# A change to a kernel

A Trainium2 kernel in raw Bass. Each change is traced through the code before it is run; then its result is given, and at the end why.

## The inputs

From the reference program:

~~~python
D_MODEL = 2048
BATCH = 1
SEQ = 256
DEPTH = 1
N_HEADS_MLA = 8
Q_LORA = 512
KV_LORA = 256
MLA_NOPE = 128
MLA_ROPE = 64
MLA_V = 128
MLA_QK = MLA_NOPE + MLA_ROPE
DIL_GROUPS = ((128, 1), (512, 4), (2048, 16))
N_DIL_GROUPS = len(DIL_GROUPS)
N_HEADS_DIL = 8
DIL_HEAD = 128
DIL_ROT = DIL_HEAD // 4
ROPE_THETA = 500000.0
D_FF = 5632
PLE_DIM = 256
EPS = 1e-6
Q_BLOCK = 128
NEG = -1e30
OFF_CQ = 0
OFF_CKV = OFF_CQ + Q_LORA
OFF_KR = OFF_CKV + KV_LORA
OFF_DIL = OFF_KR + MLA_ROPE
DIL_QKV = N_DIL_GROUPS * 3 * N_HEADS_DIL * DIL_HEAD
OFF_GATE = OFF_DIL + DIL_QKV
N_BRANCH = 2
D_IN = OFF_GATE + N_BRANCH * D_MODEL
kernel_name = "hybrid_mla_dilated_gated_macaron"
_drawn_inputs = setup_inputs
def setup_inputs(seed: int = 0) -> dict:
    key = jax.random.key(seed)
    ks = jax.random.split(key, 32)
    f32 = jnp.float32
    def nrm(k, shape, fan):
        return jax.random.normal(k, shape, f32) * fan ** -0.5
    def gain(k, shape):
        return 1.0 + 0.1 * jax.random.normal(k, shape, f32)
    Dp = DEPTH
    return {
        "x": jax.random.normal(ks[0], (BATCH, SEQ, D_MODEL), f32),
        "p": jax.random.normal(ks[1], (DEPTH, BATCH, SEQ, PLE_DIM), f32),
        "positions": jnp.arange(SEQ, dtype=jnp.int32)[None, :]
        + jax.random.randint(ks[2], (BATCH, 1), 0, 4096, dtype=jnp.int32),
        "g_ffn1": gain(ks[3], (Dp, D_MODEL)),
        "w1_gate": nrm(ks[4], (Dp, D_MODEL, D_FF), D_MODEL),
        "w1_up": nrm(ks[5], (Dp, D_MODEL, D_FF), D_MODEL),
        "w1_down": nrm(ks[6], (Dp, D_FF, D_MODEL), D_FF),
        "g_mix": gain(ks[7], (Dp, D_MODEL)),
        "w_in": nrm(ks[8], (Dp, D_MODEL, D_IN), D_MODEL),
        "g_cq": gain(ks[9], (Dp, Q_LORA)),
        "w_uq": nrm(ks[10], (Dp, Q_LORA, N_HEADS_MLA * MLA_QK), Q_LORA),
        "g_ckv": gain(ks[11], (Dp, KV_LORA)),
        "w_ukv": nrm(ks[12], (Dp, KV_LORA, N_HEADS_MLA * (MLA_NOPE + MLA_V)), KV_LORA),
        "g_q_mla": gain(ks[13], (Dp, MLA_QK)),
        "g_k_mla": gain(ks[14], (Dp, MLA_QK)),
        "g_q_dil": gain(ks[15], (Dp, N_DIL_GROUPS, DIL_HEAD)),
        "g_k_dil": gain(ks[16], (Dp, N_DIL_GROUPS, DIL_HEAD)),
        "w_br_mla": nrm(ks[17], (Dp, N_HEADS_MLA * MLA_V, D_MODEL), N_HEADS_MLA * MLA_V),
        "w_br_dil": nrm(ks[18], (Dp, N_HEADS_DIL * DIL_HEAD, D_MODEL), N_HEADS_DIL * DIL_HEAD),
        "w_o": nrm(ks[19], (Dp, D_MODEL, D_MODEL), D_MODEL),
        "g_ffn2": gain(ks[20], (Dp, D_MODEL)),
        "w2_gate": nrm(ks[21], (Dp, D_MODEL, D_FF), D_MODEL),
        "w2_up": nrm(ks[22], (Dp, D_MODEL, D_FF), D_MODEL),
        "w2_down": nrm(ks[23], (Dp, D_FF, D_MODEL), D_FF),
        "g_ple": gain(ks[24], (Dp, D_MODEL)),
        "w_ple_gate": nrm(ks[25], (Dp, D_MODEL, D_MODEL), D_MODEL),
        "w_ple_proj": nrm(ks[26], (Dp, PLE_DIM, D_MODEL), PLE_DIM),
    }
def setup_inputs(seed=0):
    import zlib
    import numpy as np
    out = dict(_drawn_inputs(seed))
    spreads = {}
    factors = {'g_cq': 6.361,
     'g_ckv': 4.235,
     'g_q_mla': 6.081,
     'g_k_mla': 6.695,
     'g_q_dil': 6.84,
     'g_k_dil': 7.211,
     'g_ple': 37.093,
     'g_ffn2': 3.411}
    for name, (base, spread) in spreads.items():
        noise = np.random.default_rng([zlib.crc32(name.encode()), seed]).standard_normal(out[name].shape)
        drawn = base * np.exp(spread * noise) if base else spread * noise
        out[name] = __import__('jax').numpy.asarray(drawn.astype(out[name].dtype))
    for name, factor in factors.items():
        out[name] = (out[name] * factor).astype(out[name].dtype)
    return out
~~~

## The kernel

This version passes the check below. Parts that the changes do not touch are left out, as marked.

~~~python
from contextlib import ExitStack
import concourse.bass as bass
from concourse import mybir
ALU = mybir.AluOpType
ACT = mybir.ActivationFunctionType
AX_X = mybir.AxisListType.X
F32 = mybir.dt.float32
F32R = mybir.dt.float32r
BF16 = mybir.dt.bfloat16
I32 = mybir.dt.int32
U16 = mybir.dt.uint16
ds = bass.ds
P = 128
BANK = 512
SLOTS = 4
# ... lines 16 to 36 left out
def hybrid_layer(nc, out, x, p, positions, g_ffn1, w1_gate, w1_up, w1_down, g_mix, w_in, g_cq, w_uq,
# ... lines 38 to 40 left out
    _, S, D = x.shape
    FF = w1_gate.shape[2]
    PLE = p.shape[3]
    LQ, LKV = g_cq.shape[1], g_ckv.shape[1]
    QK = g_q_mla.shape[1]
    GROUPS, HD = g_q_dil.shape[1:]
    NOPE = HD
# ... lines 48 to 53 left out
    T, KD, KF = S // P, D // P, FF // P
# ... lines 55 to 58 left out
    FFN_TURNS, FFN_BODY = FF // BANK, 2 * KD // 2
    MERGE_TURNS, MERGE_BODY = D // BANK, 2 * (KD // 2 + H // 2)
    counts = [FFN_TURNS * FFN_BODY, 2 * KF, KD, KD, 2 * (LQ // P), 2 * (LKV // P),
              KD, 2 * GROUPS * KD, KD, MERGE_TURNS * MERGE_BODY, 2 * KD,
              FFN_TURNS * FFN_BODY, 2 * KF, 2 * (KD + PLE // P)]
# ... lines 64 to 66 left out
    DOWN_ORDER = (0, 1, 2, 11, 3, 4, 16, 5, 17, 6, 18, 7, 19, 8, 20, 9, 21, 10, 12, 13, 14, 15)
    DOWN_PAIRS = (11, 16, 17, 18, 19, 20, 21)
    LAST_FAST = 2 * DOWN_ORDER.index(DOWN_PAIRS[-1])
    OUT_PAIRS = (2, 4)
    EARLY_CHUNKS = 8
    assert sorted(DOWN_ORDER) == list(range(KF // 2))
    assert all(n % SLOTS == 0 for n in counts)
    with ExitStack() as ctx:
# ... lines 75 to 78 left out
        ps = ctx.enter_context(nc.psum_tensor("ps", [P, 8, BANK], F32))
# ... lines 80 to 115 left out
        aTh, aTl = at("aTh", 0, [P, KF, S], F32R), at("aTl", 44 * KB, [P, KF, S], F32R)
        aR = at("aR", 44 * KB, [P, KF, S])
# ... lines 118 to 124 left out
        for q in range(len(DOWN_PAIRS)):
# ... lines 126 to 182 left out
        unit_done, first_hi = sem("unit_done"), sem("first_hi")
# ... lines 184 to 193 left out
        forms_raw, forms_hi, forms_ready, sums_ready, TH_ready, TL_ready, fast_done, p1_out, g1_free, ends_ready, ups_out, a_forms_raw, a_forms_hi, a_forms_ready, g1_out = (
            sem(n) for n in ("forms_raw", "forms_hi", "forms_ready", "sums_ready", "TH_ready", "TL_ready", "fast_done",
                             "p1_out", "g1_free", "ends_ready", "ups_out", "a_forms_raw", "a_forms_hi", "a_forms_ready", "g1_out"))
        planes_ready, planes_in = sem("planes_ready"), sem("planes_in")
        res_ready = sem("res_ready")
# ... lines 199 to 211 left out
            sem(n) for n in ("gate_out", "msig_ready", "mprod_ready", "m_sum", "m_planes_ready", "m_planes_in",
                             "m_raw", "mh_ready", "m_ready"))
        out_forms_raw, out_forms_hi, out_forms_ready = (
            sem(n) for n in ("out_forms_raw", "out_forms_hi", "out_forms_ready"))
        m_forms_raw, m_forms_hi, m_forms_ready, m_p1_out, m_g1_free, m_ends = (
            sem(n) for n in ("m_forms_raw", "m_forms_hi", "m_forms_ready", "m_p1_out", "m_g1_free", "m_ends"))
        p_turned, p_hi, p_lo, psig_ready, psig_used, last_done, last_used, out_ready, out_done = (
            sem(n) for n in ("p_turned", "p_hi", "p_lo", "psig_ready", "psig_used", "last_done", "last_used",
                             "out_ready", "out_done"))
        dve_step = sem("dve_step")
        ssq = small[:, 0:4]
        var, dev, inv, nwt = (small[:, 4 + 2 * j:6 + 2 * j] for j in range(4))
        css, cvar, cdev, cinv, cnwt = (small[:, 12 + 4 * j:16 + 4 * j] for j in range(5))
        mss, mvar, mdev, minv, mnwt = (small[:, 32 + 32 * j:64 + 32 * j] for j in range(5))
        dss, dvar, ddev, dinv, dnwt = (small[:, 32 + 32 * j:48 + 32 * j] for j in range(5))
        s_max, s_bias, s_sum, s_inv = (small[:, 192 + 16 * j:208 + 16 * j] for j in range(4))
        kss_m = small[:, 10:12]
        FAST_TURNS, FAST_PAIRS = range(1, FFN_TURNS - 1), (1, 3, 5)
        def fast(n):
            m, v = divmod(n, FFN_BODY)
            return n < FFN_TURNS * FFN_BODY and m in FAST_TURNS and v // 2 in FAST_PAIRS
        TURN_FASTS = len(FAST_TURNS) * len(FAST_PAIRS)
        FFN_FASTS = TURN_FASTS + 2 * len(DOWN_PAIRS)
        MERGE_PAIRS, GATES = (2, 4, 6), 2 * (KD // 2)
        OUT_FASTS = FFN_FASTS + (MERGE_TURNS - 1) * len(MERGE_PAIRS)
        FASTS = OUT_FASTS + 2 * len(OUT_PAIRS)
        def fasts(f, m, index=0):
            return f * FASTS + (m - 1) * len(FAST_PAIRS) + index
        def fast_merge(n):
            i, v = divmod(n - U_MERGE, MERGE_BODY)
            return 1 <= i < MERGE_TURNS and v < GATES and v // 2 in MERGE_PAIRS
        def fasts_merge(n):
            i, v = divmod(n - U_MERGE, MERGE_BODY)
            return FFN_FASTS + (i - 1) * len(MERGE_PAIRS) + MERGE_PAIRS.index(v // 2)
        def place_in(K, i):
            return 2 * DOWN_ORDER[i // 2] + i % 2 if K == KF else i
        def fast_down(K, i):
            return i < K and (DOWN_ORDER[i // 2] in DOWN_PAIRS if K == KF else i // 2 in OUT_PAIRS)
        def last_fast(K):
            return LAST_FAST if K == KF else 2 * OUT_PAIRS[-1]
        def fasts_down(r, half, i):
            if r == 2:
                return OUT_FASTS + half * len(OUT_PAIRS) + OUT_PAIRS.index(i // 2)
            return (r // 2) * FASTS + TURN_FASTS + half * len(DOWN_PAIRS) + DOWN_PAIRS.index(DOWN_ORDER[i // 2])
        def down_forms(r, c):
            return [(r // 2 * len(DOWN_PAIRS) + q, q, p) for q, p in enumerate(DOWN_PAIRS) if p // 2 == c]
        CHUNK_HIGHS = (4, 5, 6, 8, 9, 10, 12, 13)
        LATE_FORMS, LATE_HIGHS, LATE_RESTS = (0, 6, 14), (2, 8, 16), (5, 10, 18)
        def left_blocks(K, k):
            if K == KF:
                return {39: (0,), 40: (1, 2), 41: (3,)}.get(k, ())
            return {10: (0,), 11: (1,), 12: (2,), 13: (3,)}.get(k, ())
        def left_steps(K):
            return (18, 26, 35, 36) if K == KF else (2, 5, 8, 9)
        def down_done(r, p):
            return fasts_down(r, 1, 2 * DOWN_ORDER.index(p)) + 1
        def free_bank(m):
            return 0 if m % 2 else 4
        items = [(h, t) for h in range(H) for t in range(T)]
        LAST = [(0, 0, BANK, 4), (0, BANK, UNIT, 5), (1, 0, BANK, 6), (1, BANK, BANK + S, 7), (1, BANK + S, UNIT, 0)]
        PAIRS = [r * KD // 2 + (NG // 2 if r >= 2 else 0) for r in range(4)]
        C_PAIRS = PAIRS[1] + KD // 2
        def turned_by_pe(pairs):
            return pairs - sum(min(max(pairs - PAIRS[r], 0), KD // 4) for r in range(1, 4))
        block = ctx.enter_context(nc.Block())
        @block.sync
        def _(sp):
            def wide(n, j, w, k, c0, width=UNIT, waits=1):
                sp.wait_ge(lo_ready, n + waits - SLOTS)
                sp.dma_start(raw[:, j % SLOTS, 0:width], w[0, k * P:(k + 1) * P, ds(c0, width)])\
                  .then_inc(raw_in[j % SLOTS], 16)
            def square(n, j, w, k, c0, waits=1):
                if waits and not (isinstance(n, int) and n < SLOTS):
                    sp.wait_ge(lo_ready, n + waits - SLOTS)
# ... lines 286 to 320 left out
                for m in range(FFN_TURNS):
                    for v in range(FFN_BODY):
                        if f == 0 and m == 0 and v == 1:
                            load_x(0, S, BANK)
                        if f == 0 and m == 0 and v in (2, 3, 4):
                            load_x(v - 1)
                        if f == 0 and m == 0 and v == 4:
                            load_gains()
                        if f == 0 and m == 1 and v == 0:
                            load_tables()
                        if m and v == (FFN_BODY - 3 if m in FAST_TURNS else 10):
                            sp.wait_ge(planes_ready, f * FFN_TURNS + m)
                            turn_planes(planes, planes_in)
                        n = m * FFN_BODY + v
                        p, w = (v // 2, (w_gate, w_up)[v % 2]) if m in FAST_TURNS else (v % 8, (w_gate, w_up)[v // 8])
                        before = n - SLOTS
                        square(u0 + n, v, w, 2 * p, m * BANK, 2 if before >= 0 and fast(before) and before % 2 == 0 else 1)
            def down(u0, w, f):
                for half in range(2):
                    for i in range(KF):
                        if half == 0 and i == 9:
                            sp.wait_ge(planes_ready, (f + 1) * FFN_TURNS)
                            turn_planes(planes, planes_in)
                        if half == 1 and i in (26, 34):
                            turn_left(2 * f + 1, (26, 34).index(i))
                        n, k, c0 = u0 + half * KF + i, place_in(KF, i), half * UNIT
                        waits = 2 if i % 2 == 0 and i >= SLOTS and fast_down(KF, i - SLOTS) else 1
                        if fast_down(KF, i):
                            square(n, i, w, k // 2 * 2, c0 + i % 2 * BANK, waits)
                        else:
                            wide(n, i, w, k, c0, UNIT, waits)
            def turn_heads(s, t):
                sp.wait_ge(tok_apart, 2 * s + t + 1)
                sp.dma_start_transpose(tok_T[t][:, :, :, :].rearrange("p b h s -> p (b h) s"),
                                       planes_t[:, :, :].rearrange("p b c -> p (b c)")).then_inc(tok_in, 16)
            def projection(u0, c0, after=-1):
                for k in range(KD):
                    if k == 2 and after >= 1:
                        turn_heads(after - 1, 1)
                    if k == KD - 2 and after >= 0:
                        turn_heads(after, 0)
                    wide(u0 + k, k, w_in, k, c0)
            Q_COLS, K_COLS, V_COLS = (LAT + a * UNIT for a in range(3))
            load_x(0, 0, S)
            gate_up(U_GU1, w1_gate, w1_up, 0)
            down(U_DOWN1, w1_down, 0)
            for k in range(KD):
                wide(U_LAT + k, k, w_in, k, 0, LAT)
            projection(U_V0, V_COLS)
            for h in range(2):
                for k in range(LQ // P):
                    wide(U_UQ + h * (LQ // P) + k, k, w_uq, k, h * HQ, HQ)
            for h in range(2):
                for k in range(LKV // P):
# ... lines 375 to 381 left out
            for w, c0, K in ((w_in, OFF_GATE, KD), (w_in, OFF_GATE + D, KD), (w_br_mla, 0, H), (w_br_dil, 0, H)):
                for k in range(0, K, 2):
                    if j == 1:
                        turn_heads(2 * GROUPS - 1, 1)
                    square(U_MERGE + j, j, w, k, c0)
                    j += 1
            for i in range(1, MERGE_TURNS):
                for v in range(MERGE_BODY):
                    if v == 11:
                        sp.wait_ge(m_planes_ready, i)
                        turn_planes(planes_m, m_planes_in)
                    n = U_MERGE + i * MERGE_BODY + v
                    waits = 2 if fast_merge(n - SLOTS) and n % 2 == 0 else 1
                    if v < GATES:
                        square(n, v, w_in, v // 2 * 2, OFF_GATE + v % 2 * D + i * BANK, waits)
                    else:
                        square(n, v, w_br_mla if v < GATES + H // 2 else w_br_dil, (v - GATES) % (H // 2) * 2,
                               i * BANK, waits)
            for i in range(2):
                for k in range(KD):
                    if i == 0 and k == 9:
                        sp.wait_ge(m_planes_ready, MERGE_TURNS)
                        turn_planes(planes_m, m_planes_in)
                    if i == 1 and k in (10, 13):
                        turn_left(2, (10, 13).index(k))
                    n = U_WO + i * KD + k
                    waits = 2 if k % 2 == 0 and k >= SLOTS and fast_down(KD, k - SLOTS) else 1
                    if fast_down(KD, k):
                        square(n, k, w_o, k // 2 * 2, i * UNIT + k % 2 * BANK, waits)
                    else:
                        wide(n, k, w_o, k, i * UNIT, UNIT, waits)
            gate_up(U_GU2, w2_gate, w2_up, 1)
            down(U_DOWN2, w2_down, 1)
            j = 0
            for h in range(2):
                for k in range(KD):
                    wide(U_PLE + j, j, w_ple_gate, k, h * UNIT)
                    j += 1
                for k in range(PLE // P):
                    wide(U_PLE + j, j, w_ple_proj, k, h * UNIT)
                    j += 1
            for t in range(T):
                sp.wait_ge(res_ready, PRIMED + 12 + t + 1)
                sp.dma_start(out[0, t * P:(t + 1) * P, 0:UNIT], res[:, t, 0:UNIT]).then_inc(out_done, 16)
            for n, (t, c0, c1, b) in enumerate(LAST):
                sp.wait_ge(out_ready, n + 1)
                sp.dma_start(out[0, t * P:(t + 1) * P, UNIT + c0:UNIT + c1], res[:, t, UNIT + c0:UNIT + c1])\
                  .then_inc(out_done, 16)
            sp.wait_ge(out_done, (T + len(LAST)) * 16)
        @block.gpsimd
        def _(pool):
            for s in (a_ready, res_ready, dil_T, dil_ready, m_ready, mprod_ready):
                pool.sem_inc(s, PRIMED)
            pool.memset(ones[:, :], 1.0).then_inc(ones_ready, 1)
        @block.tensor
        def _(pe):
            def wide_tile(j, t, k, hi, lo, b0, width, K):
# ... lines 439 to 441 left out
                for a, w, first, last in ((xh, wh, k == 0, False), (xh, wl, False, False), (xl, wh, False, k == K - 1)):
                    for m, (c, e) in enumerate(cols):
                        mm = pe.matmul(ps[:, b0 + 2 * t + m, 0:e - c], a, w[:, s, c:e], start=first, stop=last)
# ... lines 445 to 452 left out
            def square_unit(n, j, k, hi, lo, b0, K):
                pe.wait_ge(lo_ready, n + 1)
                s = j % SLOTS
                for t in range(T):
                    for kk in range(2):
                        xh, xl = (a[:, k + kk, t * P:(t + 1) * P] for a in (hi, lo))
                        c = slice(kk * BANK, (kk + 1) * BANK)
                        first, last = k + kk == 0, k + kk == K - 1
                        pe.matmul(ps[:, b0 + t, :], xh, wh[:, s, c], start=first, stop=False)
                        pe.matmul(ps[:, b0 + t, :], xh, wl[:, s, c], start=False, stop=False)
                        mm = pe.matmul(ps[:, b0 + t, :], xl, wh[:, s, c], start=False, stop=last)
# ... lines 464 to 531 left out
            def fast_turn(u0, f, m):
                u, b0, b1 = u0 + m * FFN_BODY, free_bank(m), free_bank(m + 1)
# ... lines 534 to 537 left out
                for p in range(KD // 2):
# ... lines 539 to 544 left out
                    if p in FAST_PAIRS:
                        q = FAST_PAIRS.index(p)
                        forms = [(FH[:, a, q, :], FL[:, a, q, :]) for a in range(4)]
                        fast_pair(u + 2 * p, 2 * p, p, hTh, hTl, forms, TH, TL, q == 0, q == len(FAST_PAIRS) - 1,
                                  b0, b0 + 2, b0 + 1, b1, fasts(f, m, q))
# ... lines 550 to 552 left out
            def fast_pair(n, j, p, hi, lo, forms, sum_hi, sum_lo, first, last, b0, c12, c21, b1, count):
# ... lines 554 to 559 left out
                def block(k, t):
                    return hi[:, k, t * P:(t + 1) * P], lo[:, k, t * P:(t + 1) * P]
                def weights(slot, c):
                    return wh[:, slot, c * BANK:(c + 1) * BANK], wl[:, slot, c * BANK:(c + 1) * BANK]
                S1, S3, S2, S4 = forms
                T1, T3, T2, T4 = ((sum_hi[:, a, :], sum_lo[:, a, :]) for a in range(4))
                pe.wait_ge(lo_ready, n + 1)
                product(b0, block(kb, 0), weights(s, 1), False, False)
                product(b1, block(ka, 0), weights(s, 0), first, last).then_inc(unit_done, 1)
                pe.wait_ge(lo_ready, n + 2)
                product(c12, S4, weights(s1, 1), False, False).then_inc(unit_done, 1)
                pe.wait_ge(TL_ready, 2 * count + 1)
                product(b1 + 2, S3, T3, first, last)
                product(b1 + 3, S1, T1, first, last)
                pe.wait_ge(TL_ready, 2 * count + 2)
                product(b1 + 1, S2, T2, first, last)
                product(c21, block(kb, 1), T4, False, False).then_inc(fast_done, 1)
            def down(u0, hi, lo, K, r, ready, blocks):
                chunks = 0
                for half in range(2):
                    for i in range(K):
                        k = place_in(K, i)
                        if half == 0 and k // 4 >= chunks:
                            chunks = k // 4 + 1
                            pe.wait_ge(ready, PRIMED + blocks + chunks)
                        if half == 1 and i == 0:
                            pe.wait_ge(g1_out, 2 * (r - 1) + 1)
                        if half == 1 and i == (39 if K == KF else K - 1):
                            pe.wait_ge(res_ready, PRIMED + 4 * (r - 1) + 2)
                            pe.wait_ge(g1_out, 2 * (r - 1) + 2)
                        n, b0, b1 = u0 + half * K + i, 4 * half, 4 - 4 * half
                        if not fast_down(K, i):
                            wide_unit(n, i, k, hi, lo, b0, UNIT, k + 1 if i == K - 1 else KF + 1)
                        elif i % 2 == 0:
                            pairs = DOWN_PAIRS if K == KF else OUT_PAIRS
                            p, q = k // 2, pairs.index(k // 2)
                            if q == 0 and half == 0 and K == KF:
                                pe.wait_ge(am_ready, (r // 2 + 1) * T * FFN_TURNS)
                            if q == 0 and half == 0 and K == KD:
                                pe.wait_ge(mprod_ready, PRIMED + 2 * MERGE_TURNS)
                                pe.wait_ge(out_forms_ready, 1)
                            if q == 0 and half == 1:
                                pe.wait_ge(res_ready, PRIMED + 4 * (r - 1) + 2)
                            if half == 0 and K == KF:
                                pe.wait_ge(a_forms_ready, r // 2 * len(DOWN_PAIRS) + q + 1)
                            if K == KF:
                                forms = [(FH_d[q][:, a, :], FL_d[q][:, a, :]) for a in range(3)]
                                forms.append((hi[:, k, P:S], lo[:, k, P:S]))
                            else:
                                forms = [(FH_w[:, a, q, :], FL_w[:, a, q, :]) for a in range(4)]
                            sum_hi, sum_lo = (TH_d, TL_d) if K == KF else (TH_w, TL_w)
                            fast_pair(n, i, p, hi, lo, forms, sum_hi, sum_lo, q == 0, q == len(pairs) - 1,
                                      b0, b0 + 1, b0 + 2, b1, fasts_down(r, half, i))
            def score(first, u, scores, bank):
                h, t = items[u]
                if u:
                    pe.wait_ge(masked, first + u)
                for c, keys, parts in scores(h, t):
# ... lines 618 to 658 left out
            down(U_DOWN1, aTh, aTl, KF, 1, a_ready, 0)
# ... lines 660 to 749 left out
            last = 2 * GROUPS - 1
            pe.wait_ge(dil_ready, PRIMED + 2 * last - 2)
            qk_pass(1, U_QK + last * KD)
# ... lines 753 to 763 left out
            pe.wait_ge(dil_ready, PRIMED + 2 * last)
# ... lines 765 to 783 left out
            for i in range(1, MERGE_TURNS):
# ... lines 785 to 789 left out
                for p in range(KD // 2):
# ... lines 791 to 793 left out
                    if p in MERGE_PAIRS:
                        q = MERGE_PAIRS.index(p)
# ... lines 796 to 810 left out
            down(U_DOWN2, aTh, aTl, KF, 3, a_ready, FFN_TURNS)
# ... lines 812 to 850 left out
        def _(act):
# ... lines 852 to 897 left out
            def gate_up(u0, f):
                for n in range(FFN_TURNS * FFN_BODY):
                    m, v = divmod(n, FFN_BODY)
                    target = n + SLOTS
                    if fast(target) and target % 2:
                        half_split(u0 + target, target)
                        sums_high(fasts(f, target // FFN_BODY, FAST_PAIRS.index(target % FFN_BODY // 2)), sums, TH)
# ... lines 905 to 925 left out
                    else:
# ... lines 927 to 937 left out
                        if m and v in CHUNK_HIGHS:
                            chunk_high(f, CHUNK_HIGHS.index(v))
# ... lines 940 to 969 left out
            def last_a(f, k):
# ... lines 971 to 974 left out
                if k in LATE_HIGHS:
                    chunk_high(f, EARLY_CHUNKS + LATE_HIGHS.index(k))
            def merged_turned(i, step):
                if step == 0:
# ... lines 979 to 981 left out
                if step == 1:
# ... lines 983 to 985 left out
                if step == 2:
                    act.wait_ge(m_raw, i + 1)
                    act.activation(mTh[:, 4 * i:4 * i + 4, :], mR[:, 4 * i:4 * i + 4, :], ACT.Copy).then_inc(mh_ready, 1)
            def last_m(k):
                if k in (0, 5, 6):
                    merged_turned(MERGE_TURNS - 1, (0, 5, 6).index(k))
            def left_turned(r, K, k):
                for t in range(T):
                    if k == left_steps(K)[t]:
                        act.wait_ge(res_ready, PRIMED + 4 * (r - 1) + t + 1)
                        if t:
                            act.wait_ge(left_in, 16 * (T * (r - 1) + t))
                        elif r != 2:
                            act.wait_ge(fast_done, down_done(r, 17))
                        for b in range(2):
                            ins = act.activation(planes_r[:, b, :], res_16[:, t, 0:UNIT, b], ACT.Copy)
                        ins.then_inc(left_apart, 1)
                    if k == left_steps(K)[T + t]:
                        act.wait_ge(left_in, 16 * (T * (r - 1) + t + 1))
                        if t == 0 and r != 2:
                            act.wait_ge(fast_done, down_done(r, DOWN_PAIRS[-1]))
                        for b in range(2):
                            ins = act.activation(hR_16[:, :, 1, t * P:(t + 1) * P, b], planes_rT[t][:, b, :, :], ACT.Copy)
                        ins.then_inc(left_raw, 1)
            def left_high(r, p):
                act.wait_ge(left_raw, T * r)
                for k in (2 * p, 2 * p + 1):
                    act.activation(hTh[:, k, :], hR[:, k, 1, :], ACT.Copy,
                                   scale=gcol[:, r * KD + k:r * KD + k + 1]).then_inc(tr_hi, 1)
            def down(u0, K, r, last_turn, meanwhile=None):
                for half in range(2):
                    for k in range(K):
                        n, target = u0 + half * K + k, k + SLOTS
                        if fast_down(K, target) and target % 2:
                            half_split(n + SLOTS, target)
                            sums_high(fasts_down(r, half, target), *((sums_d, TH_d) if K == KF else (sums_w, TH_w)))
                        else:
                            ahead(n, k)
                        if half == 0:
                            last_turn(k)
                        if half == 1 and meanwhile:
                            meanwhile(k)
                        if half == 1 and k == 5:
                            squares(r, 0)
                        if half == 1:
                            left_turned(r, K, k)
                            for a in left_blocks(K, k):
                                left_high(r, a)
            def v_tile(g, b0):
                act.wait_ge(unit_done, (U_V0, U_V1, U_V2)[g] + KD)
                for t, done in ((1, v_right), (0, v_left)) if g == GROUPS - 1 else ((0, v_left), (1, v_right)):
                    act.activation(vd[:, g, t * UNIT:t * UNIT + BANK], ps[:, b0 + 2 * t, :], ACT.Copy,
                                   scale=inv[:, t:t + 1]).then_inc(done, 1)
            def square_heads(t, src, step, width):
                a = 0 if src is q_tok else 1
                if 2 * a + t:
                    act.wait_ge(mla_sq, 2 * a + t)
                if a == 0:
                    act.wait_ge(uq_tok, 2)
                    act.wait_ge(uq_tok_1, 2)
                elif t:
                    act.wait_ge(ukv_tok_1, 2)
                for h in range(H):
                    c = (a * T + t) * H + h
                    last = act.activation(sq[:, h * width:(h + 1) * width], src[:, t, h * step:h * step + width],
                                          ACT.Square, accum_out=mss[:, c:c + 1])
                last.then_inc(mla_sq, 1)
# ... lines 1053 to 1094 left out
            down(U_DOWN1, KF, 1, lambda k: last_a(0, k), tables)
# ... lines 1096 to 1125 left out
            for k in range(KD):
# ... lines 1127 to 1136 left out
                if k in (3, 4, 5, 6):
# ... lines 1138 to 1140 left out
                    for h in range(H):
                        c = (a * T + t) * H + h
                        src, step = ((q_tok, QK), (kv_tok, NOPE + HD))[a]
                        v = src[:, t, h * step:h * step + NOPE]
                        last = act.activation(v, v, ACT.Copy, scale=minv[:, c:c + 1])
                    last.then_inc(mla_scaled, 1)
# ... lines 1147 to 1203 left out
            last = 2 * GROUPS - 1
            for k in range(KD):
                ahead(U_QK + last * KD + k, k)
                follow(last - 1, 0, GROUPS - 1, k)
            evict(last, 1)
            for k in range(KD):
# ... lines 1210 to 1213 left out
                follow(last, 1, GROUPS - 1, k)
                if k == KD - 2:
                    exp(len(items), 0, prob_d, GROUPS, SCALE_DIL)
            def first_gates(u):
                ahead(U_MERGE + u, u)
                if u == KD // 2 - 1:
                    act.wait_ge(unit_done, U_MERGE + KD // 2)
                    for t in range(T):
                        last = act.activation(sg_first[:, t, :], ps[:, 2 + t, :], ACT.Copy, scale=inv[:, t:t + 1])
                    last.then_inc(gate_out, 1)
            attention(len(items), prob_d, pT_d, odh, GROUPS, SCALE_DIL, 6, 0, first_gates)
            def gate(b0, units, products):
                act.wait_ge(unit_done, units)
                act.wait_ge(mprod_ready, products)
                for t in range(T):
                    last = act.activation(sg[:, t, :], ps[:, b0 + t, :], ACT.Sigmoid, scale=inv[:, t:t + 1])
                last.then_inc(msig_ready, 1)
# ... lines 1231 to 1241 left out
            for i in range(1, MERGE_TURNS):
                for v in range(MERGE_BODY):
                    n = U_MERGE + i * MERGE_BODY + v
                    target = n + SLOTS
                    if fast_merge(target) and target % 2:
                        half_split(target, target)
                        sums_high(fasts_merge(target), sums_m, TH_m)
                    else:
                        ahead(n, v)
                    if v in (2, 6, 7):
                        merged_turned(i - 1, (2, 6, 7).index(v))
# ... lines 1253 to 1259 left out
                    if v == GATES + 1:
                        for a in range(2):
                            act.wait_ge(m_ends, 2 * (i - 1) + a + 1)
                            for t in range(T):
                                last = act.activation(ends_m[:, 2 * a + t, :], ends_m[:, 2 * a + t, :], ACT.Sigmoid,
                                                      scale=inv[:, t:t + 1])
                            last.then_inc(msig_ready, 1)
            down(U_WO, KD, 2, last_m)
            gate_up(U_GU2, 1)
            down(U_DOWN2, KF, 3, lambda k: last_a(1, k))
# ... lines 1270 to 1292 left out
        def _(dve):
# ... lines 1294 to 1324 left out
            def gate_up(u0, f):
                for n in range(FFN_TURNS * FFN_BODY):
                    m, v = divmod(n, FFN_BODY)
                    target = n + SLOTS
                    if m in FAST_TURNS and v == FFN_BODY - 1:
                        turn_ends(u0 + n + 1, m, f * len(FAST_TURNS))
                    if fast(target) and target % 2:
                        half_split(u0 + target, target)
                        sums_rest(fasts(f, target // FFN_BODY, FAST_PAIRS.index(target % FFN_BODY // 2)), sums, TH, TL)
                    else:
                        ahead(u0 + n, n)
                    if fast(target) and target % 2 == 0:
                        sums_of(u0 + target + 1, target % SLOTS,
                                fasts(f, target // FFN_BODY, FAST_PAIRS.index(target % FFN_BODY // 2)), sums, TL_ready, 2)
# ... lines 1339 to 1346 left out
                    if m not in FAST_TURNS:
# ... lines 1348 to 1350 left out
                        if m and v - 1 in CHUNK_HIGHS:
                            chunk_rest(f, CHUNK_HIGHS.index(v - 1))
                        if m and v + 1 in CHUNK_HIGHS:
                            chunk_forms(f, CHUNK_HIGHS.index(v + 1))
            def make_forms(f, step):
# ... lines 1356 to 1360 left out
                if step == 0:
                    chain(dve.tensor_tensor(whole_x[:, :, :, :], hi, lo, ALU.add))
                if step == 1:
                    chain(dve.tensor_tensor(S1, A21, A22, ALU.add))
                    dve.tensor_tensor(S3, A11, A21, ALU.subtract)
                if step == 2:
                    chain(dve.tensor_tensor(S2, S1, A11, ALU.subtract))
                if step == 3:
                    dve.tensor_tensor(S4, A12, S2, ALU.subtract).then_inc(forms_raw, 1)
                if step == 4:
# ... lines 1371 to 1393 left out
            def first_ends(f, m):
                b1 = free_bank(m + 1)
                dve.wait_ge(p1_out, f * len(FAST_TURNS) + m)
                chain(dve.tensor_tensor(ends[:, 3, :], ps[:, b1 + 1, :], ends[:, 0, :], ALU.add))
                both = ends[:, 3, :].unsqueeze(1).to_broadcast([P, 2, BANK])
                chain(dve.tensor_tensor(ends[:, 1:3, :], ps[:, b1 + 2:b1 + 4, :], both, ALU.add))
                dve.tensor_tensor(ends[:, 3, :], ps[:, b1 + 3, :], ends[:, 1, :], ALU.add).then_inc(g1_free, 1)
# ... lines 1401 to 1416 left out
                    dve.scalar_tensor_tensor(out=gs[:, t, :], in0=ups[t], scalar=inv[:, t:t + 1], in1=sg[:, t, :],
                                             op0=ALU.mult, op1=ALU.mult).then_inc(am_ready, 1)
            def chunk_forms(f, i):
                for count, q, p in down_forms(2 * f + 1, i):
                    dve.wait_ge(a_raw, f * FFN_TURNS + i + 1)
                    if q == 1:
                        dve.wait_ge(unit_done, (U_DOWN1, U_DOWN2)[f])
                    A11, A21, A12, A22 = (aR[:, 2 * p + k, t * P:(t + 1) * P] for k in range(2) for t in range(T))
                    S1, S3, S2 = (forms_d[q][:, a, :] for a in range(3))
                    chain(dve.tensor_tensor(S1, A21, A22, ALU.add))
                    dve.tensor_tensor(S3, A11, A21, ALU.subtract)
                    chain(dve.tensor_tensor(S2, S1, A11, ALU.subtract))
                    dve.tensor_tensor(A21, A12, S2, ALU.subtract).then_inc(a_forms_raw, 1)
            def chunk_rest(f, i):
                for count, q, p in down_forms(2 * f + 1, i):
                    dve.wait_ge(a_forms_hi, count + 1)
                    dve.tensor_tensor(FL_d[q][:, :, :], forms_d[q][:, :, :], FH_d[q][:, :, :].bitcast(F32), ALU.subtract)\
                       .then_inc(a_forms_ready, 1)
                dve.wait_ge(ah_ready, f * FFN_TURNS + i + 1)
                dve.tensor_tensor(aTl[:, 4 * i:4 * i + 4, :], aR[:, 4 * i:4 * i + 4, :],
                                  aTh[:, 4 * i:4 * i + 4, :].bitcast(F32), ALU.subtract).then_inc(a_ready, 1)
            def last_a(f, k):
                if k in LATE_FORMS:
# ... lines 1440 to 1446 stand in the diff
                def add(bank, dst, shape):
                    src = ps[:, bank, :]
                    for _ in shape[1:-1]:
# ... lines 1450 to 1461 stand in the diff
                                  mTh[:, 4 * i:4 * i + 4, :].bitcast(F32), ALU.subtract).then_inc(m_ready, 1)
            def last_m(k):
                if k == 7:
                    merged_rest(MERGE_TURNS - 1)
            def left_rest(r, p):
                dve.wait_ge(tr_hi, 2 * (PAIRS[r] + p) + 2)
                for k in (2 * p, 2 * p + 1):
                    dve.scalar_tensor_tensor(out=hTl[:, k, :], in0=hR[:, k, 1, :],
                                             scalar=gcol[:, r * KD + k:r * KD + k + 1], in1=hTh[:, k, :].bitcast(F32),
                                             op0=ALU.mult, op1=ALU.subtract).then_inc(tr_lo, 1)
            def down(u0, K, r, factor, last_turn, meanwhile=None):
                for half in range(2):
                    for k in range(K):
                        if k == K - 1:
                            dve.wait_ge(unit_done, u0 + half * K + K)
                            for t in range(T):
                                part = res[:, t, half * UNIT:(half + 1) * UNIT]
                                dve.scalar_tensor_tensor(out=part, in0=banks(4 * half + 2 * t, UNIT), scalar=factor,
                                                         in1=part, op0=ALU.mult, op1=ALU.add).then_inc(res_ready, 1)
                        n, target = u0 + half * K + k, k + SLOTS
                        if fast_down(K, target) and target % 2:
                            half_split(n + SLOTS, target)
                            sums_rest(fasts_down(r, half, target), *((sums_d, TH_d, TL_d) if K == KF else (sums_w, TH_w, TL_w)))
                        else:
                            ahead(n, k)
                        if fast_down(K, target) and target % 2 == 0:
                            sums_of(n + SLOTS + 1, target % SLOTS, fasts_down(r, half, target),
                                    *((sums_d, fast_done, 1) if K == KF else (sums_w, TL_ready, 2)))
                        if half == 0:
# ... lines 1491 to 1498 stand in the diff
            def rotate(x1, x2, c, s, a, b):
                dve.tensor_tensor(a, x2, s, ALU.mult)
                chain(dve.tensor_tensor(b, x1, s, ALU.mult))
                dve.tensor_tensor(x1, x1, c, ALU.mult)
                chain(dve.tensor_tensor(x2, x2, c, ALU.mult))
                dve.tensor_tensor(x1, x1, a, ALU.subtract)
                return dve.tensor_tensor(x2, x2, b, ALU.add)
            def v_tile(g, b0):
                dve.wait_ge(unit_done, (U_V0, U_V1, U_V2)[g] + KD)
                for t, done in ((1, v_right), (0, v_left)) if g == GROUPS - 1 else ((0, v_left), (1, v_right)):
                    dve.tensor_scalar(vd[:, g, t * UNIT + BANK:(t + 1) * UNIT], ps[:, b0 + 2 * t + 1, :], inv[:, t:t + 1],
                                      None, ALU.mult).then_inc(done, 1)
            def mask(first, u, prob, masks, n_keys, scale, bank):
                h, t = items[u]
                n = n_keys * (t + 1) * P
                dve.wait_ge(score_done, first + u + 1)
                if u >= 2:
                    dve.wait_ge(prob_turned, first + u - 1)
                a = prob[:, u % 2, 0:n].rearrange("p (g c) -> p g c", g=n_keys)
                s = banks(bank, n).rearrange("p (g c) -> p g c", g=n_keys)
                chain(dve.tensor_tensor_reduce(a, s, masks(t), 1.0, -3.0e38, ALU.add, ALU.max, s_max[:, u:u + 1]))
                dve.tensor_scalar(s_bias[:, u:u + 1], s_max[:, u:u + 1], -scale, None, ALU.mult).then_inc(masked, 1)
# ... lines 1521 to 1568 left out
            down(U_DOWN1, KF, 1, 0.5, lambda k: last_a(0, k), angles)
# ... lines 1570 to 1702 left out
            last = 2 * GROUPS - 1
            for k in range(KD):
                ahead(U_QK + last * KD + k, k)
                follow(last - 1, 0, GROUPS - 1, k)
            for k in range(KD):
# ... lines 1708 to 1711 left out
                follow(last, 1, GROUPS - 1, k)
# ... lines 1713 to 1726 left out
            def merge_forms(step):
# ... lines 1728 to 1732 left out
                if step == 0:
                    chain(dve.tensor_tensor(whole_m[:, :, :, :], hi, lo, ALU.add))
                if step == 1:
                    chain(dve.tensor_tensor(S1, A21, A22, ALU.add))
                    dve.tensor_tensor(S3, A11, A21, ALU.subtract)
                if step == 2:
                    chain(dve.tensor_tensor(S2, S1, A11, ALU.subtract))
                    dve.tensor_tensor(S4, A12, S2, ALU.subtract).then_inc(m_forms_raw, 1)
                if step == 5:
# ... lines 1742 to 1746 left out
            def out_forms(step):
                if step == 0:
                    for q, p in enumerate(OUT_PAIRS):
# ... lines 1750 to 1755 left out
                if step == 1:
                    chain(dve.tensor_tensor(S1, A21, A22, ALU.add))
                    dve.tensor_tensor(S3, A11, A21, ALU.subtract)
                if step == 2:
                    chain(dve.tensor_tensor(S2, S1, A11, ALU.subtract))
                    dve.tensor_tensor(S4, A12, S2, ALU.subtract).then_inc(out_forms_raw, 1)
                if step == 3:
# ... lines 1763 to 1787 left out
            for i in range(1, MERGE_TURNS):
                for v in range(MERGE_BODY):
                    n = U_MERGE + i * MERGE_BODY + v
                    target = n + SLOTS
# ... lines 1792 to 1794 left out
                    if fast_merge(target) and target % 2:
                        half_split(target, target)
                        sums_rest(fasts_merge(target), sums_m, TH_m, TL_m)
# ... lines 1798 to 1801 left out
                    if fast_merge(target) and target % 2 == 0:
                        sums_of(target + 1, target % SLOTS, fasts_merge(target), sums_m, fast_done, 1)
# ... lines 1804 to 1807 left out
                    if i == MERGE_TURNS - 1 and v in (GATES - 2, GATES - 1, GATES + 1, GATES + H // 2):
                        out_forms((GATES - 2, GATES - 1, GATES + 1, GATES + H // 2).index(v))
# ... lines 1810 to 1814 left out
            down(U_DOWN2, KF, 3, 0.5, lambda k: last_a(1, k))
# ... lines 1816 to 1847 left out
    P, NEG, THETA = 128, -1e30, 500000.0
# ... lines 1849 to 1877 left out
~~~

## The check

Each version is built for the chip and then run in the instruction-level simulator with its race detector on. The run must end, and the outputs must be finite and agree with the reference within bounds. A version can fail by a data race, a semaphore race, a deadlock, NaN or inf, wrong values, a read of memory that it has not written, or a refusal by the build. The simulator fills memory that was never written with NaN and refuses most reads of bytes that still belong to an earlier tile.

## Change 1, to the kernel above

~~~diff
--- before.py
+++ after.py
@@ -1440,7 +1440,7 @@
                     chunk_forms(f, EARLY_CHUNKS + LATE_FORMS.index(k))
                 if k in LATE_RESTS:
                     chunk_rest(f, EARLY_CHUNKS + LATE_RESTS.index(k))
-            def down_ends(r, half, factor, last):
+            def down_ends(r, half, factor, last, step):
                 b1 = 4 - 4 * half
                 dve.wait_ge(fast_done, fasts_down(r, half, last) + 1)
                 out = res[:, :, half * UNIT:(half + 1) * UNIT].rearrange("p t (c d) -> p t c d", c=2)
@@ -1450,12 +1450,15 @@
                         src = src.unsqueeze(1)
                     return dve.scalar_tensor_tensor(out=dst, in0=src.to_broadcast(shape), scalar=factor, in1=dst,
                                                     op0=ALU.mult, op1=ALU.add)
-                add(b1, out[:, 0, :, :], [P, 2, BANK])
-                chain(add(b1, out[:, 1, :, :], [P, 2, BANK]))
-                add(b1 + 1, out[:, 0, 1, :], [P, BANK])
-                chain(add(b1 + 1, out[:, 1, :, :], [P, 2, BANK]))
-                chain(add(b1 + 2, out[:, 1, :, :], [P, 2, BANK]))
-                add(b1 + 3, out[:, :, 1, :], [P, T, BANK]).then_inc(g1_out, 1)
+                if step == 1:
+                    add(b1, out[:, 0, :, :], [P, 2, BANK])
+                    chain(add(b1, out[:, 1, :, :], [P, 2, BANK]))
+                if step == 2:
+                    add(b1 + 1, out[:, 0, 1, :], [P, BANK])
+                    chain(add(b1 + 1, out[:, 1, :, :], [P, 2, BANK]))
+                if step == 3:
+                    chain(add(b1 + 2, out[:, 1, :, :], [P, 2, BANK]))
+                    add(b1 + 3, out[:, :, 1, :], [P, T, BANK]).then_inc(g1_out, 1)
             def merged_rest(i):
                 dve.wait_ge(mh_ready, i + 1)
                 dve.tensor_tensor(mTl[:, 4 * i:4 * i + 4, :], mR[:, 4 * i:4 * i + 4, :],
@@ -1491,8 +1494,8 @@
                             last_turn(k)
                         if half == 1 and meanwhile:
                             meanwhile(k)
-                        if k == last_fast(K) + 1:
-                            down_ends(r, half, factor, last_fast(K))
+                        if k - last_fast(K) in (1, 2, 3):
+                            down_ends(r, half, factor, last_fast(K), k - last_fast(K))
                         if half == 1:
                             for a in left_blocks(K, k):
                                 left_rest(r, a)
~~~

### Trace

1. The diff, hunk by hunk.
   - Hunk 1: `down_ends` gains a `step` argument.
   - Hunk 2: its six `add` calls are cut into step 1 (bank b1), step 2 (bank b1+1) and step 3 (banks b1+2 and b1+3, with the `g1_out` increment). They touch PSUM banks b1 to b1+3, `res`, `dve_step` through `chain`, and `fast_done` and `g1_out`.
   - Hunk 3: the single call at `k == last_fast(K) + 1` becomes one call per k at last_fast+1, +2 and +3.

2. Trips. `DOWN_ORDER.index(21)` is 16, so LAST_FAST is 32 and the steps fall at k = 33, 34, 35 of 44. For K = KD = 16, `2 * OUT_PAIRS[-1]` is 8, so they fall at k = 9, 10, 11. Each step runs once per half. `g1_out` still rises once per half, now two trips later. The counts 2(r-1)+1 and 2(r-1)+2 stay right.

3. Does the order inside the six adds hold? add1 writes out[:,0]; add2 writes out[:,1] and is chained; add3 rewrites out[:,0,1]; add4 rewrites out[:,1] and is chained; add5 is chained; add6 rewrites out[:,:,1]. The cuts fall after chained add2 and after chained add4. Every chain stays between the same pair of adds, so nothing inside the group loses its order. The operands are the same views as before.

4. Does the repeated `dve.wait_ge(fast_done, ...)` matter? It waits for one fixed count three times, and the later two are already met. `b1`, `out` and the nested `add` are rebuilt on each call. This closes.

5. Can the later `g1_out` starve PE? In half 0, PE needs it at half 1, i = 0, and DVE reaches step 3 at k = 35 or 11 without needing any half-1 unit to be done. In half 1 with KF, PE waits at i = 39. DVE's k = 35 needs only fast pair 32/33 and the split of unit 39, whose slot was used by unit 35, ahead of that wait. With KD, PE waits at i = 15; DVE's k = 11 splits unit 15, whose slot was used by unit 11. The new predecessor `left_rest` at k = 10 waits for `tr_hi`, given by ACT at its k = 10 after `left_raw`. SP's `turn_left` at k = 13 follows loads that need only lo of earlier units. No cycle shows.

6. PSUM banks. In half 0, b1 = 4, so DVE reads banks 4 to 7 while the ordinary units write banks 0 to 3. Half 1 writes banks 4 to 7 only after `pe.wait_ge(g1_out, 2 * (r - 1) + 1)`, which now comes after step 3. In half 1, DVE reads banks 0 to 3, and PE stops at i = 39 or 15 for the second count. No new bank meeting appears.

7. `res` has another writer: at `k == K - 1` the DVE runs `scalar_tensor_tensor(out=part, ..., in1=part, ...)` over `res[:, t, half * UNIT:(half + 1) * UNIT]`. It reads and rewrites the columns that add6 wrote. What orders add6 before it? add6 carries only `.then_inc(g1_out, 1)`, not a chain. The Trainium skill's page on VectorE says the pipeline drain does not make a same-engine read-after-write safe without a semaphore; it also says one intervening DVE operation removes the stale read as measured on silicon. The kernel itself does not rely on distance: add2 is chained although add1→add3 and add2→add4 each have an operation between them.

8. The semaphore path, then, is `dve.wait_ge(unit_done, u0 + half * K + K)`. PE finishes the half's last unit after its lo arrives, and DVE makes the lo of unit k+4 at trip k.
   - KF: the lo of unit 43 is made at k = 39. That is after step 3 at k = 35, so add6 → lo_ready → PE → unit_done → part closes in both halves.
   - KD, half 1: unit 15 sits behind `pe.wait_ge(g1_out, 2 * (r - 1) + 2)`, so add6 itself gates unit_done. This closes.
   - KD, half 0: the lo of unit 15 is made by `ahead(n, k)` at k = 11, and `ahead` stands before the `down_ends` call in that trip. Step 3 therefore comes after the lo that unit 15 waits for. Before the change, add6 was at k = 9, with the lo of units 14 and 15 after it.

9. Could another wait in trips 12 to 14 carry add6 back to DVE?
   - Their targets are 16, 17 and 18, so `fast_down` is false and only `ahead` runs. `last_m` acts only at k = 7, and `left_rest` and `meanwhile` need half 1.
   - The raw load of local unit 18 waits for `lo_ready` at n + 1 - 4, which is unit 14's lo, made at k = 10, before step 3. Units 16 and 17 need less.
   - A slot reused for unit 18 needs PE past unit 14 only.
   - On PE, the `g1_out` wait for half 0 comes at half 1, i = 0, after unit 15, so it does not gate the count u0 + 16.
   - ACT's printed half-0 work in `last_m` touches the merged planes and waits for neither `g1_out` nor the new lo.
   - The body of `ahead` is left out, as is the WO call on DVE; no printed line supplies a chain here.

10. Bytes of that meeting: add6 writes columns 512 to 1023 of both t tiles of the left half of `res`. The two `part` operations at k = 15 read and rewrite columns 0 to 1023. The pair is both read-after-write and write-after-write. add5 is ordered, being chained before add6; only add6 hangs loose. Queue order and three splits lie between, so values would probably come out right, but no semaphore proves completion.

11. Later users of `res` (the `res_ready` readers) sit behind `part`, so they add nothing separate. In half 1, `left_turned` reads only the left half while the ends write the right half.

12. Weighing. Deadlock, banks, counts and chains inside the group close. The remaining fault is the output projection (r = 2), half 0: moving add6 to trip 11 puts it behind the last lo that `unit_done` depended on, so add6 and the k = 15 update of `res` lose their only printed order. A detector that requires semaphore order on one engine, as the chains suggest, would be expected to report this as a data race. The doubt is whether the unseen `ahead` closes it, or whether in-order distance is accepted.

Verdict before the run: it fails with a data race (chance of passing: 27 in 100).

### Result

The version failed with a data race.

~~~text
RaceCondition: Single-core race (core 0)
READ(res_49) without proper synchronization with prior op WRITE(res_49) which is DVE instruction #1542, but this READ is only synchronized with DVE instructions through #1541.
Prior Instruction I-20774 : DVE TensorScalarPtr wait:S[dve_step]>=287 out=[dt.float32@res_49_set+512:[[4096, 128], [2048, 2], [1, 512]]] in=[dt.float32@ps_set+3584:[[4096, 128], [0, 2], [1, 512]], 1, dt.float32@res_49_set+512:[[4096, 128], [2048, 2], [1, 512]]] op0=AluOpType.mult reverse0=False op1=AluOpType.add reverse1=False apply_transpose=False is_tensor_scalar_addr=False is_scalar_tensor_tensor=True is_tensor_tensor_scan=False negate_second_output=False  update:S[g1_out]++1
Current Instruction I-20782 : DVE TensorScalarPtr wait:S[unit_done]>=548 out=[dt.float32@res_49_set:[[4096, 128], [1, 1024]]] in=[dt.float32@ps_set:[[4096, 128], [1, 1024]], 1, dt.float32@res_49_set:[[4096, 128], [1, 1024]]] op0=AluOpType.mult reverse0=False op1=AluOpType.add reverse1=False apply_transpose=False is_tensor_scalar_addr=False is_scalar_tensor_tensor=True is_tensor_tensor_scan=False negate_second_output=False  update:S[res_ready]++1
~~~

## Trying a fix

Steps 8 and 10 found this. I-20774 reads `ps_set+3584`, bank 7, so it is add6 of half 0; I-20782 waits for `unit_done` 548, likely U_WO + KD. DVE needs a completion wait for add6, and `g1_out` already counts it.

~~~diff
--- before.py
+++ after.py
@@ -1477,4 +1477,5 @@
                     for k in range(K):
                         if k == K - 1:
+                            dve.wait_ge(g1_out, 2 * (r - 1) + half + 1)
                             dve.wait_ge(unit_done, u0 + half * K + K)
                             for t in range(T):
~~~

For r = 1, 2, 3 the two halves wait for 1 to 6, one increment each, issued by DVE at k = 35 or 11, before the wait at k = 43 or 15. No deadlock or early count follows, and the next increment is issued after the wait. Both `part` updates then follow add6. The risk is a second fault in the moved adds hidden by this report; the banks and chains hold, so a pass is likely. Chance of passing: 91 in 100.

The patched version passed the check.

The run confirms that the added wait orders add6 before the `part` updates and that the split adds pass; it was not run on a chip. The patch cures the fault and keeps all three steps. In r = 1 and r = 3, and in half 1 of r = 2, order was there already, so the wait repeats it. "likely U_WO + KD" rests on left-out lines; the printed `counts` before WO sum to 532, which agrees.

## Why change 1 failed

The rule, from the message, is that queue order on DVE does not count as synchronization. Before the change, the low parts of units 14 and 15 followed all six adds, so `lo_ready`, PE and `unit_done` carried the order back. The VectorE page of the Trainium skill agrees for read-after-write but measured one intervening DVE operation as enough; the body of `ahead` is left out, so harm on a chip is unclear (not run).

The trace in hindsight. The verdict before the run was right. Step 8 decided it, and steps 8 and 10 hold. Step 9 rested partly on the left-out body of `ahead`, and "values would probably come out right" in step 10 was a guess that the result does not test. The result settles two doubts: nothing in the left-out lines orders the pair, and in-order distance on DVE is not accepted. The patched version then passed with a wait on the count that add6 already raised.

To carry over. When a DVE instruction moves to a later trip of a pipelined loop, recheck each later same-engine use of its output that was ordered only through another engine's count: the increment that fed that count may now be issued before the moved instruction.
